# A change to a kernel

A Trainium2 kernel in raw Bass. Each change is traced through the code before it is run; then its result is given, and at the end why.

## The inputs

From the reference program:

~~~python
D_MODEL = 1024
BATCH = 1
SEQ = 512
DEPTH = 1
FOX_HEADS = 4
FOX_HEAD_DIM = D_MODEL // 16
RET_HEADS = 4
RET_HEAD_DIM = D_MODEL // 16
GDN_HEADS = 4
GDN_HEAD_DIM = D_MODEL // 8
FOX_WIDTH = FOX_HEADS * FOX_HEAD_DIM
RET_WIDTH = RET_HEADS * RET_HEAD_DIM
GDN_WIDTH = GDN_HEADS * GDN_HEAD_DIM
D_MIX = FOX_WIDTH + RET_WIDTH + GDN_WIDTH
Q_BLOCK = 128
RET_CHUNK = 128
GDN_CHUNK = 64
CONV_WIDTH = 4
RET_ANGLE_BASE = 10000.0
N_GROUPS = 4
EXPERTS_PER_GROUP = 8
TOP_K_EXPERTS = 2
EXPERT_FF = D_MODEL // 4
NORM_EPS = 1e-6
IN_SPLITS = (FOX_WIDTH, FOX_WIDTH, FOX_WIDTH, FOX_HEADS,
             RET_WIDTH, RET_WIDTH, RET_WIDTH, RET_WIDTH,
             GDN_WIDTH, GDN_WIDTH, GDN_WIDTH, GDN_WIDTH, GDN_HEADS, GDN_HEADS)
D_IN = sum(IN_SPLITS)
kernel_name = "hybrid_fox_retnet_gdn_hmoe"
F32 = jnp.float32
~~~

The reference program's inputs, by name, type and shape:

~~~text
x: float32 [1, 512, 1024]
norm1_w: float32 [1, 1024]
w_in: float32 [1, 1024, 3852]
fox_forget_bias: float32 [1, 4]
gdn_conv_w: float32 [1, 4, 1536]
gdn_a_log: float32 [1, 4]
gdn_dt_bias: float32 [1, 4]
gdn_norm_w: float32 [1, 128]
w_out: float32 [1, 1024, 1024]
norm2_w: float32 [1, 1024]
router_group_w: float32 [1, 1024, 4]
router_group_b: float32 [1, 4]
router_expert_w: float32 [1, 1024, 32]
router_expert_b: float32 [1, 4, 8]
expert_w1: float32 [1, 4, 8, 1024, 256]
expert_w3: float32 [1, 4, 8, 1024, 256]
expert_w2: float32 [1, 4, 8, 256, 1024]
final_norm_w: float32 [1024]
~~~

## The kernel

This version passes the check below. Parts that the changes do not touch are left out, as marked.

~~~python
from contextlib import ExitStack
import math
import numpy as np
import concourse.bass as bass
from concourse import mybir
F32 = mybir.dt.float32
F32R = mybir.dt.float32r
I32 = mybir.dt.int32
U32 = mybir.dt.uint32
ACT = mybir.ActivationFunctionType
ALU = mybir.AluOpType
AX_X = mybir.AxisListType.X
P = 128
D = 1024
S = 512
T = S // P
KC = D // P
HK = KC // 2
NH = 4
HD = 64
GW = NH * P
EPS = 1e-6
NG = 4
EG = 8
NE = NG * EG
FF = 256
CAP = 64
PAIRS = NE // 2
NEG = -1e30
LEVELS = 6
FQ, FK, FV, FFG = 0, 256, 512, 768
RQ, RK, RV, RG = 772, 1028, 1284, 1540
GQ, GK, GV, GZ, GA, GB = 1796, 2308, 2820, 3332, 3844, 3848
WMAX = 260
GROUPS = [("n", "zb", GZ + 260, 260), ("n", "fv", FV, 260),
# ... lines 36 to 39 left out
GIDX = {g[1]: i for i, g in enumerate(GROUPS)}
NIN = len(GROUPS)
NOUT = 4
GR_IN = 2 * NIN
GR = GR_IN + 2 * NOUT
AFTER = {g: [] for g in range(GR_IN)}
# ... lines 46 to 63 left out
FOX = [(u // T, u % T) for u in range(NH * T)]
KSTEPS = len(FOX) + 2
WS = {3 * n: n for n in range(1, T)}
OO = {3 * n + 1: n for n in range(T)}
RS = {3 * n + 2: n for n in range(NH)}
RO = {3 * n + 3: n for n in range(NH)}
MT = [2, 3, 0, 1, 4, 5, 6, 7]
PW = [S - j * P for j in range(T)]
POFF = [sum(PW[:j]) for j in range(T)]
def tensor_orders():
# ... lines 74 to 121 left out
    for n in range(NOUT):
        a += [("y", NIN + n, t) for t in range(T)]
    b += [("hT", 0), ("hT", 1), ("lgT",)] + [("hT", c) for c in range(2, KC)] + [("lg",), ("rank",)]
    return a, b
ORDER_A, ORDER_B = tensor_orders()
BANK = {}
for _base, _order in ((0, ORDER_A), (4, ORDER_B)):
    _uses, _at, _held = [0] * 4, 0, None
    for _name in _order:
        if _at % 4 == _held:
# ... lines 132 to 138 left out
CONST = {}
_at = 0
for _name, _n in [("ident", P), ("eps", 1), ("eps128", 1), ("ones", P), ("iota", CAP), ("tok1", T), ("thr", 8),
                  ("desc", NE), ("gdesc", NG), ("rankm", P), ("tri", P), ("strict", P), ("negmask", P), ("nM1", P),
                  ("cos", T * 32), ("sin", T * 32), ("nM", LEVELS * P), ("dm", NH * S)]:
    CONST[_name] = (_at, _n)
    _at += _n
NCONST = _at
NSTAY = CONST["tri"][0]
def constant_table():
    c = np.zeros((P, NCONST), np.float32)
    def put(name, v):
        a, n = CONST[name]
        c[:, a:a + n] = np.asarray(v, np.float32).reshape(P, n)
    r = np.arange(P)
    row, col = r[:, None], r[None, :]
    put("tri", row <= col)
    put("rankm", row < col)
# ... lines 157 to 167 left out
    for h in range(NH):
        rel = np.arange(S)[None, :] - row
        dm.append(np.where(rel >= 0, np.exp(np.maximum(rel, 0) * math.log1p(-(2.0 ** (-5 - h)))), 0.0) * HD ** -0.5)
    put("dm", np.stack(dm, 1))
    lin = (np.arange(HD // 2, dtype=np.float32) / np.float32(HD // 2 - 1)).astype(np.float32)
    inv = (np.float32(1.0) / np.power(np.float32(10000.0), lin).astype(np.float32)).astype(np.float32)
    pos = (np.arange(T)[None, :] * P + row).astype(np.float32)
    ang = (pos[:, :, None] * inv[None, None, :]).astype(np.float32).astype(np.float64)
    put("cos", np.cos(ang))
    put("sin", np.sin(ang))
    put("iota", np.tile(np.arange(CAP), (P, 1)))
    put("tok1", pos + 1)
    put("thr", np.tile(np.arange(8) * CAP, (P, 1)))
    put("desc", np.tile(NE - np.arange(NE), (P, 1)))
    put("gdesc", np.tile(NG - np.arange(NG), (P, 1)))
    put("eps", np.full((P, 1), EPS))
    put("eps128", np.full((P, 1), EPS * P))
    return c
def build(nc, consts, x, n1w, w_in, foxb, convw, alog, dtb, gnw, w_out, n2w, rgw, rgb, rew, reb,
          ew1, ew3, ew2, fnw, out):
    KB = 1024
    BASE = 16512
# ... lines 190 to 192 left out
    RM = R2 + 29 * KB
# ... lines 194 to 199 left out
    with ExitStack() as ctx:
        def at(name, shape, offset, dt=F32):
            return nc.alloc_sbuf_tensor_at(name, shape, dt, offset=BASE + offset)
        def sem(name):
            return ctx.enter_context(nc.semaphore(name))
        arena = ctx.enter_context(nc.sbuf_tensor("arena", [P, (229344 - BASE) // 4 - 16], F32))
        CT = at("CT", [P, NCONST], C0)
        def const(name, *dims):
            a, n = CONST[name]
            v = CT[:, a:a + n]
            return v if not dims else v.rearrange(dims[0], **dims[1])
        tri, ident, strict, negmask = const("tri"), const("ident"), const("strict"), const("negmask")
        ones, eps = const("ones"), const("eps")
        nM = const("nM", "p (l n) -> p l n", dict(l=LEVELS))
        dm = const("dm", "p (h n) -> p h n", dict(h=NH))
# ... lines 215 to 218 left out
        PDT = at("PDT", [P, 4], q0 + 32)
        PAL = at("PAL", [P, 4], q0 + 64)
        PFB = at("PFB", [P, 4], q0 + 96)
        PRB = at("PRB", [P, NG + NE], q0 + 128)
        PCW = at("PCW", [P, 4, 12], q0 + 288)
        PGN = at("PGN", [P, P], q0 + 480)
        assert q0 + 480 + 512 <= R1
        hHi = at("hHi", [P, KC, S], R1, F32R)
        hLo = at("hLo", [P, KC, S], R1 + 16 * KB, F32R)
        gsz = HK * WMAX * 4
        raw = [at(f"raw{i}", [P, HK, WMAX], R2 + i * gsz) for i in range(3)]
# ... lines 230 to 253 left out
        PT = [at(f"PT{i}", [P, T, P], R9 + (16 + 2 * i) * KB) for i in range(2)]
        small = at("small", [P, 1024], R9 + 16 * KB)
        attnT = at("attnT", [P, T, NH, P], R5)
        def pair(name, slot):
            return [at(f"{name}{i}", [P, NH, P], R4 + (slot * 2 + i) * 2 * KB) for i in range(2)]
# ... lines 259 to 276 left out
        def sml(a, n):
            return small[:, a:a + n]
        GAB = sml(0, 32).rearrange("p (t n) -> p t n", t=T)
        FFT = sml(32, 16).rearrange("p (t n) -> p t n", t=T)
# ... lines 281 to 288 left out
        pb = [ctx.enter_context(nc.psum_tensor(f"bank{i}", [P, 512], F32)) for i in range(8)]
# ... lines 290 to 313 left out
        def psum(name):
            return pb[BANK[name][0]]
        def wait_full(e, name):
            b, n = BANK[name]
            e.wait_ge(full[b], n + 1)
        def release(ins, name):
            return ins.then_inc(free[BANK[name][0]], 1)
        tcol = {"v0": 8, "v1": 10, "k0": 4, "k1": 6, "q0": 0, "q1": 2}
        CONVN = {"v0": 0, "v1": 2, "k0": 4, "k1": 6, "q0": 8, "q1": 10}
        x2 = at("x2", [P, T, D], R3)
        SLOT = [113 * KB, 65 * KB, 17 * KB]
        W13_AT = [SLOT[0], SLOT[1] + 16 * KB, SLOT[2]]
        W2_AT = [SLOT[0] + 32 * KB, SLOT[1], SLOT[2] + 32 * KB]
        x2T = at("x2T", [P, KC, S], R3 + 16 * KB)
        sqj = at("sqj", [P, 256], R3 + 32 * KB)
        h2 = at("h2", [P, T, D], R3 + 16 * KB)
        rtA = at("rtA", [P, 1024], R3 + 32 * KB)
        n2b = at("n2b", [P, D], 161 * KB)
        rtB = at("rtB", [P, 1024], R3 + 36 * KB)
        fnb = at("fnb", [P, D], SLOT[0] + 36 * KB)
        rw = at("rw", [P, KC, NG + NE], R3 + 40 * KB)
        n2p = at("n2p", [P, KC], R3 + 40 * KB + KC * (NG + NE) * 4)
        lgs = at("lgs", [P, S], R3 + 38 * KB)
        assert R3 + 40 * KB + KC * (NG + NE + 1) * 4 <= 229344 - BASE
        w13 = [at(f"w13_{i}", [P, 2, 2, KC * FF], W13_AT[i]) for i in range(3)]
        w2 = [at(f"w2_{i}", [P, 2, 2 * D], W2_AT[i]) for i in range(3)]
        xT = at("xT", [P, KC, P], 161 * KB)
        xg = [at(f"xg{i}", [P, D], R3 + (16 + 4 * i) * KB) for i in range(3)]
        oy0 = C0 + -(-NSTAY * 4 // 32) * 32
        oy = [at(f"oy{i}", [P, D], oy0 + 4 * i * KB) for i in range(3)]
        assert oy0 + 12 * KB <= q0
        sa = at("sa", [P, FF], R3 + 28 * KB)
        hid = at("hid", [P, 2, P], R3 + 29 * KB)
        hidT = at("hidT", [P, 2, P], R3 + 30 * KB)
        sel = at("sel", [P, T, 2, CAP], R3 + 36 * KB)
        selw = at("selw", [P, T, 2, CAP], R3 + 38 * KB)
        emp = at("emp", [P, 1], R3 + 31 * KB)
        dst_i = [at(f"dst{i}", [P, 1], R3 + 31 * KB + 32 * (i + 1), I32) for i in range(3)]
        tok_i = [at(f"tok{i}", [P, 1], R3 + 31 * KB + 32 * (i + 4), I32) for i in range(3)]
        dsts = at("dsts", [P, PAIRS], R3 + 31 * KB + 256, I32)
        yt = [at(f"yt{i}", [P, 2, D], SLOT[0] + 8 * KB * i) for i in range(T)]
        jk = at("jk", [P, D], SLOT[0] + 32 * KB)
        rv4 = lambda a, n, w: (rtA if n == 0 else rtB)[:, a:a + T * w].rearrange("p (t n) -> p t n", t=T)
        Wt, rank, oh1, oh2, LG = rv4(0, 0, NE), rv4(128, 0, NE), rv4(256, 0, NE), rv4(384, 0, NE), rv4(512, 0, NG + NE)
        r1 = lambda i: rtA[:, 656 + 4 * i:660 + 4 * i]
        gm, gmx, gsum, gp, m1, m2, mm1, e2, den, gate0, gate1, ss2, r2, ssf, rf = (r1(i) for i in range(15))
        ssp = rtA[:, 740:756]
        Mc = rtA[:, 760:760 + (T + 1) * NE]
        cmax = rtA[:, 720:721]
        npf = rtA[:, 721:722]
        npi = at("npi", [P, 1], R3 + 32 * KB + 4 * 736, I32)
        ml, t32, M32, ge = rv4(0, 1, NE), rv4(128, 1, NE), rv4(256, 1, NE), rv4(384, 1, NG)
        goh, gd, pen, t8 = rv4(400, 1, NG), rv4(416, 1, NG), rv4(432, 1, NG), rtB[:, 448:456]
        h2d = nc.dram_tensor("h2d", [S, D], F32, kind="Internal")
        yd = nc.dram_tensor("yd", [2 * S, D], F32, kind="Internal")
        w1v = ew1[0].rearrange("g e (p c) f -> (g e) p (c f)", c=KC)
        w3v = ew3[0].rearrange("g e (p c) f -> (g e) p (c f)", c=KC)
        w2v = ew2[0].rearrange("g e (p c) d -> (g e) p (c d)", c=2)
        outv = out[0].rearrange("(t p) d -> t p d", p=P)
        s_n2 = sem("s_n2"); s_rw = sem("s_rw"); ss2_done = sem("ss2_done"); h2_done = sem("h2_done"); s_h2d = sem("s_h2d")
        h2p_done = sem("h2p_done"); h2s_done = sem("h2s_done"); rw_ready = sem("rw_ready"); lg_used = sem("lg_used"); ssp_done = sem("ssp_done"); ssp_sum = sem("ssp_sum"); r2_done = sem("r2_done")
        rexp_in = sem("rexp_in"); rexp_done = sem("rexp_done")
        m_done = sem("m_done"); route_done = sem("route_done")
        slots_freed = sem("slots_freed")
        w13_full = [sem(f"w13_full{i}") for i in range(3)]
        w2_full = [sem(f"w2_full{i}") for i in range(3)]
        sel_ready = sem("sel_ready"); idx_full = sem("idx_full"); idx_ready = sem("idx_ready"); gathered = [sem(f"gathered{i}") for i in range(3)]
        xt_full = sem("xt_full"); xt_ready = sem("xt_ready"); up_full = sem("up_full"); sa_ready = sem("sa_ready"); loop_self = sem("loop_self"); next_rank = sem("next_rank"); pool_step = sem("pool_step")
        hid_ready = sem("hid_ready"); ht_full = sem("ht_full"); ht_ready = sem("ht_ready")
        oyA = sem("oyA"); oyB = sem("oyB"); scattered = [sem(f"scattered{i}") for i in range(3)]; s_fn = sem("s_fn")
        s_y = [sem(f"s_y{t}") for t in range(T)]
        acc_done = sem("acc_done"); ssf_done = sem("ssf_done"); fin_done = sem("fin_done")
        def turned_view(a):
            return a.rearrange("q (c p) -> q p c", c=KC)
        def plain_view(a):
            return a.rearrange("q (p c) -> q p c", c=KC)
        def passes(e, unit, start=None, stop=None):
            e.wait_ge(route_done, 1)
            n = e.value_load(npi[0:1, 0:1], min_val=1, max_val=S // CAP)
            with e.Fori(0, n) as p:
                def of(i, s):
                    n0, n12 = p * 6 + i, p * 5 + i
                    return p * PAIRS + i * 3 + s, i * 3 + s, s, n12 if s else n0, n0 + 1 if s == 2 else n12
                if start is not None:
                    start(p)
                with e.Fori(0, 4) as i:
                    for s in range(3):
                        unit(*of(i, s), True, True)
                unit(*of(4, 0), True, True)
                unit(*of(4, 1), False, True)
                unit(*of(4, 2), False, True)
                unit(*of(5, 0), False, False)
                if stop is not None:
                    stop(p)
        block = ctx.enter_context(nc.Block())
        @block.sync
        def _(sp):
            for t in range(T):
                sp.dma_start(X0[:, t, :], x[0, t * P:(t + 1) * P, :]).then_inc(s_x[t], 16)
                if t == 0:
                    sp.dma_start(CT[:, 0:NSTAY], consts[:, 0:NSTAY]).then_inc(s_const, 16)
                    sp.dma_start(n1b[:, :], n1w[0:1, :].broadcast_to([P, D])).then_inc(s_n1, 16)
            def granule(g):
                if g >= 3:
                    sp.wait_ge(wlo_done, g - 2)
                if g < GR_IN:
                    _, _, c0, w = GROUPS[g // 2]
                    src = w_in[0]
                else:
                    c0, w = 256 * ((g - GR_IN) // 2), 256
                    src = w_out[0]
                k0 = (g % 2) * HK * P
                sp.dma_start(raw[g % 3][:, :, 0:w],
                             src[k0:k0 + HK * P, c0:c0 + w].rearrange("(c p) n -> p c n", p=P)
                             ).then_inc(raw_full[g % 3], 16)
            for g in range(3):
                granule(g)
            sp.dma_start(CT[:, NSTAY:], consts[:, NSTAY:]).then_inc(s_const2, 16)
            for g in range(3, GR_IN + 4):
                granule(g)
            sp.wait_ge(mixg_done, NH)
            for t in range(T):
                sp.dma_start(x2[:, t, :], x[0, t * P:(t + 1) * P, :]).then_inc(s_x2, 16)
            sp.dma_start(n2p[:, :], n2w[0].rearrange("(c p) -> p c", p=P),
                         allow_slow_non_contiguous=True).then_inc(s_rw, 16)
            sp.dma_start(rw[:, :, 0:NG], rgw[0].rearrange("(c p) g -> p c g", p=P)).then_inc(s_rw, 16)
            sp.dma_start(rw[:, :, NG:], rew[0].rearrange("(c p) g -> p c g", p=P)).then_inc(s_rw, 16)
            def pick(q):
                return bass.ds(q * 2, 2) if not isinstance(q, int) else slice(2 * q, 2 * q + 2)
            def load_w1(q, s):
                sp.dma_start(w13[s][:, :, 0, :], w1v[pick(q)].rearrange("e p n -> p e n")).then_inc(w13_full[s], 16)
            def load_w3(q, s):
                sp.dma_start(w13[s][:, :, 1, :], w3v[pick(q)].rearrange("e p n -> p e n")).then_inc(w13_full[s], 16)
            def load_w2(q, s):
                sp.dma_start(w2[s][:, :, :], w2v[pick(q)].rearrange("e p n -> p e n")).then_inc(w2_full[s], 16)
            def load(U, q, s, behind=3):
                sp.wait_ge(up_full, U - behind + 2)
                load_w1(q, s)
                load_w3(q, s)
                sp.wait_ge(slots_freed, U + 4 - behind)
                load_w2(q, s)
            granule(GR_IN + 4)
            sp.wait_ge(slots_freed, 1)
            load_w1(0, 0)
            granule(GR_IN + 5)
            load_w3(0, 0)
            sp.dma_start(n2b[:, :], n2w[0:1, :].broadcast_to([P, D])).then_inc(s_n2, 16)
            granule(GR_IN + 6)
            load_w2(0, 0)
            granule(GR_IN + 7)
            sp.wait_ge(hlo_done, 2 * T + KC)
            load_w1(1, 1)
            load_w3(1, 1)
            sp.wait_ge(slots_freed, 3)
            load_w2(1, 1)
            load_w1(2, 2)
            for t in range(T):
                if t < T // 2:
                    sp.wait_ge(h2_done, t + 1)
                else:
                    sp.wait_ge(h2p_done, t - T // 2 + 1)
                sp.dma_start(h2d.ap()[t * P:(t + 1) * P, :], h2[:, t, :]).then_inc(s_h2d, 16)
            load_w3(2, 2)
            load_w2(2, 2)
            sp.wait_ge(route_done, 1)
            n = sp.value_load(npi[0:1, 0:1], min_val=1, max_val=S // CAP)
            with sp.Fori(0, n) as p:
                with sp.Fori(1, 5) as i:
                    for s in range(3):
                        load(p * PAIRS + i * 3 + s, i * 3 + s, s)
                load(p * PAIRS + 15, 15, 0)
                with sp.If(p + 1 < n):
                    for s in range(3):
                        load(p * PAIRS + PAIRS + s, s, s, 1 if s == 0 else 3)
            for s in range(3):
                sp.wait_ge(scattered[s], n * (96 if s == 0 else 80) + 16)
            for t in range(T):
                sp.dma_start(yt[t][:, :, :], yd.ap().rearrange("(k t p) d -> t p k d", k=2, p=P)[t]).then_inc(s_y[t], 16)
                if t == 0:
                    sp.dma_start(fnb[:, :], fnw.rearrange("(a d) -> a d", a=1).broadcast_to([P, D])).then_inc(s_fn, 16)
            for t in range(T):
                sp.wait_ge(fin_done, t + 1)
                sp.dma_start(outv[t], x2[:, t, :]).then_inc(s_out, 16)
            sp.wait_ge(s_out, 16 * T)
        @block.tensor
        def _(pe):
            order = {0: list(ORDER_A), 1: list(ORDER_B)}
            def begin(name):
                b, n = BANK[name]
                assert order[b // 4].pop(0) == name, name
                if n:
                    pe.wait_ge(free[b], n)
                return pb[b]
            def end(ins, name):
                ins.then_inc(full[BANK[name][0]], 1)
            def granule(g):
                pe.wait_ge(wlo_done, g + 1)
                half = g % 2
                n = g // 2
                hi, lo = whi[g % 2], wlo[g % 2]
                kind, w = ("n", 256) if g >= GR_IN else (GROUPS[n][0], GROUPS[n][3])
                for b in range(T if kind == "n" else 2):
# ... lines 516 to 519 left out
                    for c in range(HK):
# ... lines 521 to 531 left out
                        for i, (l, r) in enumerate(terms):
                            m = pe.matmul(o, l, r, start=(kc == 0 and i == 0), stop=(kc == KC - 1 and i == 2),
                                          skip_group_check=True)
                    if half == 1:
# ... lines 536 to 544 left out
            def four(name, f):
                ps = begin(name)
                for h in range(NH):
                    o = ps[:, h * P:(h + 1) * P]
                    m = f(h, o)
                end(m, name)
            def mm(o, l, r):
                return pe.matmul(o, l, r, start=True, stop=True)
# ... lines 553 to 703 left out
            for c in MT:
# ... lines 705 to 710 left out
                four(("mT", c), lambda t, o: pe.transpose(o, mix[:, t, c * P:(c + 1) * P], ident))
            pe.wait_ge(hlo_done, 2 * T + KC)
            def turn_x2(n):
                for c in (2 * n, 2 * n + 1):
                    pe.wait_ge(x2_done, T * (n + 1))
                    four(("hT", c), lambda t, o: pe.transpose(o, x2[:, t, c * P:(c + 1) * P], ident))
            def logits(n):
                ps = begin(("lgT",)) if n == 0 else psum(("lgT",))
                if n == 0:
                    pe.wait_ge(rw_ready, 1)
                for c in (2 * n, 2 * n + 1):
                    b, used = BANK[("hT", c)]
                    pe.wait_ge(free[b], used + 1)
                    m = pe.matmul(ps[0:NG + NE, :], rw[:, c, :], x2T[:, c, :], start=(c == 0), stop=(c == KC - 1),
                                  skip_group_check=True)
                if n < NOUT - 1:
                    m.then_inc(lg_used, 1)
                else:
                    end(m, ("lgT",))
# ... lines 730 to 752 left out
            def indices(U):
                pe.wait_ge(sel_ready, U + 1)
                pe.wait_ge(idx_ready, U + 1)
                for t in range(T):
                    m = pe.matmul(pb[0][:, 0:1], selw[:, t, :, :], ones[:, 0:1], start=(t == 0), stop=(t == T - 1))
                m.then_inc(idx_full, 1)
            def turn(U, s, use):
                pe.wait_ge(gathered[s], use * 16 + 16)
                pe.wait_ge(xt_ready, U + 1)
                for c in range(KC):
                    m = pe.transpose(pb[1 + c // 4][:, (c % 4) * P:(c % 4 + 1) * P], xg[s][:, c * P:(c + 1) * P], ident)
                m.then_inc(xt_full, 1)
            def start(p):
                indices(p * PAIRS)
                indices(p * PAIRS + 1)
                turn(p * PAIRS, 0, p * 6)
                indices(p * PAIRS + 2)
            def unit(U, q, s, use, nuse, ahead, more):
                if ahead:
                    indices(U + 3)
                pe.wait_ge(xt_ready, U + 2)
                pe.wait_ge(w13_full[s], use * 32 + 32)
                pe.wait_ge(hid_ready, U + 1)
                for c in range(KC):
                    for e in range(2):
                        r = slice(e * CAP, (e + 1) * CAP)
                        m = pe.matmul(pb[3][r, :], xT[:, c, r], w13[s][:, e, :, c * FF:(c + 1) * FF],
                                      start=(c == 0), stop=(c == KC - 1), skip_group_check=True)
                m.then_inc(up_full, 1)
                if more:
                    turn(U + 1, (s + 1) % 3, nuse)
                pe.wait_ge(hid_ready, U + 2)
                pe.wait_ge(ht_ready, U + 1)
                for c in range(2):
                    m = pe.transpose(pb[4][:, c * P:(c + 1) * P], hid[:, c, :], ident)
                m.then_inc(ht_full, 1)
                pe.wait_ge(ht_ready, U + 2)
                pe.wait_ge(w2_full[s], use * 16 + 16)
                pe.wait_ge(oyA, U + 1)
                pe.wait_ge(oyB, U + 1)
                for n in range(2):
                    for c in range(2):
                        for e in range(2):
                            r = slice(e * CAP, (e + 1) * CAP)
                            m = pe.matmul(pb[5 + n][r, :], hidT[:, c, r],
                                          w2[s][:, e, c * D + n * 512:c * D + (n + 1) * 512],
                                          start=(c == 0), stop=(c == 1), skip_group_check=True)
                m.then_inc(slots_freed, 1)
            passes(pe, unit, start)
        def weight_high(e, g):
            w = 256 if g >= GR_IN else GROUPS[g // 2][3]
            e.wait_ge(raw_full[g % 3], 16 * (g // 3 + 1))
            if g >= 2:
                e.wait_ge(gran_used, g - 1)
            e.activation(whi[g % 2][:, :, 0:w], raw[g % 3][:, :, 0:w], ACT.Copy).then_inc(whi_done, 1)
        @block.scalar
        def _(act):
            cnt = [0]
            def link(ins):
                cnt[0] += 1
                ins.then_inc(act_self, 1)
                act.wait_ge(act_self, cnt[0])
            act.dma_start(PW48[:, :], convw[0].rearrange("k (b p) -> (k b) p", p=P)).then_inc(s_cw, 16)
            for dst, src in ((PDT[:, :], dtb[0:1, :].broadcast_to([P, 4])),
                             (PAL[:, :], alog[0:1, :].broadcast_to([P, 4])),
                             (PFB[:, :], foxb[0:1, :].broadcast_to([P, 4])),
# ... lines 819 to 823 left out
            for t in range(T):
                act.wait_ge(s_x[t], 16)
                link(act.activation(junk[:, :], X0[:, t, :], ACT.Square, accum_out=ssx[:, t:t + 1]))
                act.activation(ssx[:, t:t + 1], ssx[:, t:t + 1], ACT.Sqrt, scale=1.0 / D, bias=eps).then_inc(ssx_done, 1)
            weight_high(act, 0)
            weight_high(act, 1)
# ... lines 830 to 837 left out
            def evac(n):
                kind, what, _, w = GROUPS[n]
                if kind == "n":
# ... lines 841 to 858 left out
                    act.wait_ge(free[BANK[name][0]], BANK[name][1] + 1)
                    act.sem_inc(y_copied, 1) if what not in ("zb", "za", "rg") else act.sem_inc(z_in, 1)
                elif what in ("fq", "fk"):
                    for b in range(2):
# ... lines 863 to 867 left out
                else:
                    for b in range(2):
# ... lines 870 to 883 left out
                        else:
                            dst = (kT if what[0] == "k" else qT)[:, h, :]
                        act.activation(dst, cacc[i % 2][:, :], ACT.Silu).then_inc(silu_done, 1)
            def task(k):
                if k[0] == "evac":
# ... lines 889 to 906 left out
                elif k[0] == "ss" and k[1] == 1:
                    act.wait_ge(ss_read, 2)
                    act.activation(rks, ssk, ACT.Sqrt, bias=eps)
                    act.activation(rqs[:, :], ssq, ACT.Sqrt, scale=float(P), bias=const("eps128")).then_inc(root_done, 1)
                elif k[0] == "prep":
# ... lines 912 to 946 left out
            act.wait_ge(z_in, 3)
            act.activation(mix[:, :, 256:D], mix[:, :, 256:D], ACT.Silu).then_inc(silu2_done, 1)
            for i in range(4):
                name = ("rT", i)
# ... lines 951 to 955 left out
            for k in range(KSTEPS):
# ... lines 957 to 992 left out
                if k == 16:
                    act.wait_ge(ssr_done, 2)
                    act.activation(ssx4, ssx4, ACT.Sqrt, scale=1.0 / HD, bias=eps).then_inc(rtr_done, 1)
                    act.activation(ssn, ssn, ACT.Sqrt, scale=1.0 / P, bias=eps).then_inc(rtr_done, 1)
            for c in MT:
                name = ("mT", c)
                wait_full(act, name)
                act.activation(hHi[:, c, :], psum(name)[:, :], ACT.Copy).then_inc(hhi_done, 1)
            def squares_and_columns(n):
                for t in range(T):
                    act.wait_ge(x2_done, T * n + t + 1)
                    link(act.activation(sqj[:, :], x2[:, t, n * 256:(n + 1) * 256], ACT.Square,
                                        accum_out=ssp[:, 4 * t + n:4 * t + n + 1]))
                if n == NOUT - 1:
                    act.sem_inc(ssp_done, 1)
                for c in (2 * n, 2 * n + 1):
                    name = ("hT", c)
                    wait_full(act, name)
                    release(act.activation(x2T[:, c, :], psum(name)[:, :], ACT.Copy), name)
            for j in range(2 * NOUT):
                if j + 2 < 2 * NOUT:
                    weight_high(act, GR_IN + j + 2)
                if j and j % 2 == 0:
                    squares_and_columns(j // 2 - 1)
            squares_and_columns(NOUT - 1)
            act.wait_ge(ssp_sum, 1)
            act.activation(ss2, ss2, ACT.Sqrt, scale=1.0 / D, bias=eps).then_inc(ss2_done, 1)
            name = ("lgT",)
            wait_full(act, name)
            release(act.activation(lgs[0:NG + NE, :], psum(name)[0:NG + NE, :], ACT.Copy), name)
            act.wait_ge(r2_done, 1)
            for t in range(T // 2, T):
                act.activation(turned_view(h2[:, t, :]), plain_view(x2[:, t, :]), ACT.Copy,
                               scale=r2[:, t:t + 1]).then_inc(h2s_done, 1)
            act.wait_ge(rexp_in, 1)
            act.activation(gd, gd, ACT.Exp).then_inc(rexp_done, 1)
            act.wait_ge(rexp_in, 2)
            act.activation(e2, mm1, ACT.Exp).then_inc(rexp_done, 1)
            def turned(U):
                act.wait_ge(xt_full, U + 2)
                act.wait_ge(up_full, U + 1)
                act.activation(xT[:, 0:4, :], pb[1][:, :].rearrange("p (c n) -> p c n", n=P), ACT.Copy)
                act.activation(xT[:, 4:8, :], pb[2][:, :].rearrange("p (c n) -> p c n", n=P), ACT.Copy).then_inc(xt_ready, 1)
            def unit(U, q, s, use, nuse, ahead, more):
                act.wait_ge(up_full, U + 2)
                act.activation(sa[:, :], pb[3][:, 0:FF], ACT.Silu).then_inc(sa_ready, 1)
                if more:
                    turned(U + 1)
                act.wait_ge(ht_full, U + 2)
                act.activation(hidT[:, :, :], pb[4][:, 0:2 * P].rearrange("p (c n) -> p c n", n=P), ACT.Copy).then_inc(ht_ready, 1)
                act.wait_ge(slots_freed, U + 4)
                act.wait_ge(scattered[s], use * 16 + 16)
                act.activation(oy[s][:, 512:D], pb[6][:, :], ACT.Copy).then_inc(oyB, 1)
            passes(act, unit, lambda p: turned(p * PAIRS))
            for t in range(T):
                act.wait_ge(acc_done, t + 1)
                act.activation(jk[:, :], yt[t][:, 0, :], ACT.Square, accum_out=ssf[:, t:t + 1]).then_inc(ssf_done, 1)
                act.wait_ge(ssf_done, 2 * t + 1)
                act.activation(ssf[:, t:t + 1], ssf[:, t:t + 1], ACT.Sqrt, scale=1.0 / D, bias=eps).then_inc(ssf_done, 1)
        @block.gpsimd
        def _(pool):
            cnt = [0]
            def link(ins):
                cnt[0] += 1
                ins.then_inc(pool_self, 1)
                pool.wait_ge(pool_self, cnt[0])
            def weight_low(g):
                w = 256 if g >= GR_IN else GROUPS[g // 2][3]
                pool.wait_ge(whi_done, g + 1)
                pool.tensor_tensor(wlo[g % 2][:, :, 0:w], raw[g % 3][:, :, 0:w], whi[g % 2][:, :, 0:w].bitcast(F32),
                                   ALU.subtract).then_inc(wlo_done, 1)
            def bc(m):
                return m.unsqueeze(1).broadcast_to([P, NH, P])
            weight_low(0)
            weight_low(1)
            def squares(k):
                for h in range(NH):
                    n = NH * k + h
                    pool.wait_ge(silu_done, NH + n + 1)
                    if k:
                        wait_full(pool, ("ss", 0))
                    src = (kT if k == 0 else qT)[:, h, :]
                    pool.tensor_tensor(nrm[n % 4][:, :], src, src, ALU.mult).then_inc(sq_done, 1)
# ... lines 1076 to 1093 left out
                    rotary(rk, 2)
            def rotary(r, n):
                pool.wait_ge(y_copied, n + 1)
                v = r[:, :, :].rearrange("p t (h s n) -> p t h s n", h=NH, s=2)
                t1, t2 = v[:, :, :, 0, :], v[:, :, :, 1, :]
                co = cosT.unsqueeze(2).broadcast_to([P, T, NH, 32])
                si = sinT.unsqueeze(2).broadcast_to([P, T, NH, 32])
                if n == 2:
                    pool.wait_ge(rot_done, 1)
                pool.tensor_tensor(rtmp[0][:, :, :, :], t1, co, ALU.mult)
                pool.tensor_tensor(rtmp[1][:, :, :, :], t2, si, ALU.mult)
                pool.tensor_tensor(rtmp[2][:, :, :, :], t1, si, ALU.mult)
                link(pool.tensor_tensor(rtmp[3][:, :, :, :], t2, co, ALU.mult))
                pool.tensor_tensor(t1, rtmp[0][:, :, :, :], rtmp[1][:, :, :, :], ALU.subtract)
                pool.tensor_tensor(t2, rtmp[2][:, :, :, :], rtmp[3][:, :, :, :], ALU.add).then_inc(rot_done, 1)
            for g in range(GR_IN):
                weight_low(g + 2)
                for k in AFTER[g]:
                    task(k)
            pool.wait_ge(silu2_done, 1)
            for t in range(T):
                m4 = mix[:, t, GW:D].rearrange("p (h n) -> p h n", h=NH)
                j = pool.tensor_tensor(m4, m4, bc(PGN[:, :]), ALU.mult)
            j.then_inc(zg_done, 1)
            for t in range(T):
                pool.wait_ge(og_done, t + 1)
                pool.tensor_tensor(gsq[t][:, :, :], kbg[:, t, :, :], kbg[:, t, :, :], ALU.mult).then_inc(sqr_done, 1)
            pool.wait_ge(oret_done, NH)
            pool.tensor_tensor(osq[:, :, :], oret[:, :, :], oret[:, :, :], ALU.mult).then_inc(sqr_done, 1)
            for g in range(GR_IN, GR - 2):
                weight_low(g + 2)
                if g == GR_IN + 2:
                    pool.wait_ge(s_rw, 48)
                    pool.tensor_tensor(rw[:, :, :], rw[:, :, :], n2p[:, :].unsqueeze(2).broadcast_to([P, KC, NG + NE]),
                                       ALU.mult).then_inc(rw_ready, 1)
            pool.wait_ge(s_n2, 16)
            for t in range(T // 2, T):
                pool.wait_ge(h2s_done, t - T // 2 + 1)
                pool.tensor_tensor(turned_view(h2[:, t, :]), turned_view(h2[:, t, :]), plain_view(n2b[:, :]),
                                   ALU.mult).then_inc(h2p_done, 1)
            pool.wait_ge(s_h2d, 16 * T)
            def gather(U, s, turned):
                pool.wait_ge(idx_ready, U + 2)
                pool.wait_ge(xt_full, turned + 1)
                pool.sem_inc(pool_step, 1)
                pool.indirect_dma_start(xg[s][:, :], None, h2d.ap()[:, :],
                                        bass.IndirectOffsetOnAxis(ap=tok_i[s][:, 0:1].bitcast(U32), axis=0),
                                        bounds_check=S - 1, oob_is_err=False).then_inc(gathered[s], 16)
            def unit(U, q, s, use, nuse, ahead, more):
                if ahead:
                    gather(U + 3, s, U + 1)
                pool.wait_ge(oyA, U + 2)
                pool.wait_ge(oyB, U + 2)
                pool.sem_inc(pool_step, 1)
                pool.indirect_dma_start(yd.ap()[:, :],
                                        bass.IndirectOffsetOnAxis(ap=dst_i[s][:, 0:1].bitcast(U32), axis=0),
                                        oy[s][:, :], None, bounds_check=2 * S - 1, oob_is_err=False).then_inc(scattered[s], 16)
            pool.wait_ge(route_done, 1)
            for k in range(3):
                pool.dma_start(oy[k][:, 0:KC], fnw.rearrange("(p c) -> p c", c=KC)).then_inc(scattered[k], 16)
            def start(p):
                for k in range(3):
                    gather(p * PAIRS + k, k, p * PAIRS)
            passes(pool, unit, start)
        @block.vector
        def _(dve):
            cnt = [0]
            def link(ins):
                cnt[0] += 1
                ins.then_inc(dve_self, 1)
                dve.wait_ge(dve_self, cnt[0])
            def v4(name):
                return psum(name)[:, :].rearrange("p (h n) -> p h n", h=NH)
            dve.wait_ge(s_n1, 16)
            for t in range(T):
                dve.wait_ge(ssx_done, t + 1)
                link(dve.reciprocal(rx[:, t:t + 1], ssx[:, t:t + 1]))
                dve.scalar_tensor_tensor(out=X0[:, t, :], in0=X0[:, t, :], scalar=rx[:, t:t + 1], in1=n1b[:, :],
                                         op0=ALU.mult, op1=ALU.mult).then_inc(xn_done, 1)
            for t in range(T):
                for i in range(2):
                    name = ("xT", t, i)
                    dve.wait_ge(hhi_done, 2 * t + i + 1)
                    tk = slice(t * P, (t + 1) * P)
                    cs = slice(4 * i, 4 * i + 4)
                    j = dve.tensor_tensor(hLo[:, cs, tk], psum(name)[:, :].rearrange("p (c n) -> p c n", n=P),
                                          hHi[:, cs, tk].bitcast(F32), ALU.subtract)
                    release(j, name)
                    dve.wait_ge(free[BANK[name][0]], BANK[name][1] + 1)
                    dve.sem_inc(hlo_done, 1)
            def evac(n):
                kind, what, _, _ = GROUPS[n]
                if what not in CONVN:
                    return
                for b in range(2):
# ... lines 1189 to 1202 left out
            def gates():
                dve.wait_ge(y_copied, 1)
                dve.wait_ge(z_in, 1)
                dve.wait_ge(s_par, 16 * 6)
                dtv = PDT[:, :].unsqueeze(1).broadcast_to([P, T, 4])
                fbv = PFB[:, :].unsqueeze(1).broadcast_to([P, T, 4])
                dve.tensor_tensor(z8[:, :, 0:4], GAB[:, :, 0:4], dtv, ALU.add)
                link(dve.tensor_tensor(hv[:, :, 4:8], FFT, fbv, ALU.add))
                link(dve.tensor_scalar(z8[:, :, 4:8], hv[:, :, 4:8], -1.0, None, ALU.mult))
                dve.scalar_tensor_tensor(out=az, in0=z8, scalar=-1.0, in1=z8, op0=ALU.mult, op1=ALU.max).then_inc(gexp_in, 1)
                dve.wait_ge(gexp_done, 1)
                link(dve.tensor_scalar(dd, e8, 2.0, None, ALU.add))
                link(dve.reciprocal(sv, dd))
                link(dve.tensor_tensor(sv, sv, e8, ALU.mult))
                link(dve.tensor_tensor(qv, sv, sv, ALU.mult))
                link(dve.tensor_scalar(hv, qv, 1.0 / 17, None, ALU.mult))
                for c in (15, 13, 11, 9, 7, 5, 3):
                    link(dve.scalar_tensor_tensor(out=hv, in0=hv, scalar=1.0 / c, in1=qv, op0=ALU.add, op1=ALU.mult))
                link(dve.scalar_tensor_tensor(out=hv, in0=hv, scalar=1.0, in1=sv, op0=ALU.add, op1=ALU.mult))
                link(dve.tensor_scalar(sp8, z8, 0.0, None, ALU.max))
                link(dve.scalar_tensor_tensor(out=sp8, in0=hv, scalar=2.0, in1=sp8, op0=ALU.mult, op1=ALU.add))
                link(dve.tensor_scalar(eb, eb, 1.0, None, ALU.add))
                dve.reciprocal(beta, eb)
                t3 = lambda a: a.rearrange("p (t n) -> p t n", t=T)
                link(dve.tensor_tensor(t3(gg), sp8[:, :, 0:4], ea.unsqueeze(1).broadcast_to([P, T, 4]), ALU.mult))
                dve.tensor_scalar(t3(lf), sp8[:, :, 4:8], -1.0, None, ALU.mult)
                dve.tensor_scalar(gg, gg, -1.0, None, ALU.mult).then_inc(gates_done, 1)
            def task(k):
                if k[0] == "evac":
# ... lines 1232 to 1234 left out
                elif k[0] == "gcum":
                    wait_full(dve, k)
                    dve.tensor_copy(cum, psum(k)[:, 0:48]).then_inc(cum_done, 1)
                    dve.wait_ge(cum_done, 1)
                    dve.tensor_scalar(c8, cum[:, 32:48], -float(HD ** 0.5), None, ALU.mult).then_inc(cum_done, 1)
                    release(dve.tensor_tensor(tl, cum[:, 16:32], cum[:, 0:16], ALU.subtract), k)
                    dve.wait_ge(free[BANK[k][0]], BANK[k][1] + 1)
# ... lines 1242 to 1310 left out
                    def update(name, dst, in1, op, s):
                        wait_full(dve, name)
                        release(dve.tensor_tensor(dst, v4(name), in1, op), name)
                        b, n = BANK[name]
                        dve.wait_ge(free[b], n + 1)
                        dve.sem_inc(s, 1)
# ... lines 1317 to 1328 left out
            for k in range(KSTEPS):
                if k < 16:
# ... lines 1331 to 1343 left out
                    dve.wait_ge(free[BANK[name][0]], BANK[name][1] + 1)
                    dve.tensor_scalar(nmx[:, k:k + 1], mx[:, k:k + 1], -float(HD ** -0.5), None, ALU.mult).then_inc(sx_ready, 1)
                if k in WS:
                    n = WS[k]
# ... lines 1348 to 1388 left out
                if k >= 2:
# ... lines 1390 to 1393 left out
                    link(dve.reciprocal(ri[:, u:u + 1], rs[:, u:u + 1]))
                    j = dve.tensor_scalar(mix[:, t, h * HD:(h + 1) * HD], psum(name)[:, 0:HD], ri[:, u:u + 1], None, ALU.mult)
                    release(j, name)
                    dve.wait_ge(free[BANK[name][0]], BANK[name][1] + 1)
# ... lines 1398 to 1432 left out
            dve.sem_inc(slots_freed, 2)
            dve.wait_ge(ssp_done, 1)
            dve.tensor_reduce(ss2, ssp.rearrange("p (t n) -> p t n", t=T), AX_X, ALU.add).then_inc(ssp_sum, 1)
            dve.wait_ge(ss2_done, 1)
            dve.reciprocal(r2, ss2).then_inc(r2_done, 1)
            dve.wait_ge(r2_done, 1)
            dve.wait_ge(s_n2, 16)
            dve.wait_ge(lg_used, T // 2)
            for t in range(T // 2):
                dve.scalar_tensor_tensor(out=turned_view(h2[:, t, :]), in0=plain_view(x2[:, t, :]), scalar=r2[:, t:t + 1],
# ... lines 1443 to 1449 left out
            def top(src, desc, mx_, one, scratch, n):
                b = lambda a: a.unsqueeze(2).broadcast_to([P, T, n])
                link(dve.tensor_reduce(mx_, src, AX_X, ALU.max))
                link(dve.tensor_tensor(scratch, src, b(mx_), ALU.is_equal))
                link(dve.tensor_tensor(scratch, scratch, desc.unsqueeze(1).broadcast_to([P, T, n]), ALU.mult))
                link(dve.tensor_reduce(gmx, scratch, AX_X, ALU.max))
                link(dve.tensor_tensor(one, scratch, b(gmx), ALU.is_equal))
# ... lines 1457 to 1485 left out
            dve.wait_ge(rexp_done, 2)
            link(dve.tensor_scalar(den, e2, 1.0, None, ALU.add))
            link(dve.reciprocal(den, den))
            link(dve.tensor_tensor(gate0, gp, den, ALU.mult))
# ... lines 1490 to 1493 left out
            link(dve.tensor_reduce(cmax, psum(name)[:, T * NE:(T + 1) * NE], AX_X, ALU.max))
            link(dve.tensor_scalar(t8, const("thr"), cmax, None, ALU.is_lt))
            link(dve.tensor_reduce(npf, t8, AX_X, ALU.add))
            for one_ahead in (idx_full, idx_ready, xt_full, xt_ready, up_full, hid_ready, ht_full, ht_ready, oyA, oyB):
                dve.sem_inc(one_ahead, 1)
            dve.tensor_copy(npi[:, :], npf).then_inc(route_done, 1)
            def entries(U, q, s, turned):
                dve.wait_ge(idx_full, U + 1)
                ev = lambda a: a[:, :, bass.ds(q * 2, 2)] if not isinstance(q, int) else a[:, :, 2 * q:2 * q + 2]
                b = lambda a: ev(a).unsqueeze(3).broadcast_to([P, T, 2, CAP])
                it = const("iota").unsqueeze(1).broadcast_to([P, 2 * T, CAP]).rearrange("p (t e) n -> p t e n", t=T)
# ... lines 1505 to 1510 left out
                dve.wait_ge(xt_full, turned + 1)
                dve.tensor_scalar(tok_i[s][:, :], col(dsts, q), (S - 1) | (4 * S), None, ALU.bitwise_and).then_inc(idx_ready, 1)
            def link2(ins, n):
                ins.then_inc(loop_self, 1)
                dve.wait_ge(loop_self, n)
            def col(a, q):
                return a[:, bass.ds(q, 1)] if not isinstance(q, int) else a[:, q:q + 1]
            def unit(U, q, s, use, nuse, ahead, more):
                if ahead:
                    entries(U + 3, q + 3, s, U + 1)
                dve.wait_ge(sa_ready, U + 1)
                dve.wait_ge(ht_full, U + 1)
                v = lambda a: a.rearrange("q (p c) -> q p c", c=2)
                dve.tensor_tensor(hid[:, :, :].rearrange("q c p -> q p c"), v(sa[:, :]), v(pb[3][:, FF:2 * FF]),
                                  ALU.mult).then_inc(hid_ready, 1)
                dve.wait_ge(slots_freed, U + 4)
                dve.wait_ge(scattered[s], use * 16 + 16)
                dve.tensor_copy(dst_i[s][:, :], col(dsts, q))
                dve.tensor_copy(oy[s][:, 0:512], pb[5][:, :]).then_inc(oyA, 1)
            def stop(p):
                dve.tensor_scalar(rank, rank, -float(CAP), None, ALU.add).then_inc(next_rank, 1)
                dve.wait_ge(next_rank, p + 1)
            dve.wait_ge(s_h2d, 16 * T)
            def start(p):
                for k in range(3):
                    entries(p * PAIRS + k, k, k, p * PAIRS)
            passes(dve, unit, start, stop)
            def final_norm(t):
                dve.wait_ge(ssf_done, 2 * t + 2)
                link(dve.reciprocal(rf[:, t:t + 1], ssf[:, t:t + 1]))
                dve.scalar_tensor_tensor(out=x2[:, t, :], in0=yt[t][:, 0, :], scalar=rf[:, t:t + 1], in1=fnb[:, :],
                                         op0=ALU.mult, op1=ALU.mult).then_inc(fin_done, 1)
# ... lines 1543 to 1553 left out
_INS = ["x", "norm1_w", "w_in", "fox_forget_bias", "gdn_conv_w", "gdn_a_log", "gdn_dt_bias", "gdn_norm_w", "w_out",
        "norm2_w", "router_group_w", "router_group_b", "router_expert_w", "router_expert_b",
        "expert_w1", "expert_w3", "expert_w2", "final_norm_w"]
_OUTS = [((1, S, D), "float32")]
def kernel(**inputs):
# ... lines 1559 to 1565 left out
    args = [nc.dram_tensor("const_dram", table.shape, _mybir.dt.from_np(table.dtype), kind="ExternalInput").ap()]
    for name in _INS:
        a = _np.ascontiguousarray(inputs[name])
        arrays[f"in_{name}_dram"] = a
        args.append(nc.dram_tensor(f"in_{name}_dram", a.shape, _mybir.dt.from_np(a.dtype), kind="ExternalInput").ap())
    for i, (shape, dtype) in enumerate(_OUTS):
        dt = _mybir.dt.from_np(_np.dtype(dtype))
        args.append(nc.dram_tensor(f"out_{i}_dram", shape, dt, kind="ExternalOutput").ap())
# ... lines 1574 to 1577 left out
~~~

## The check

Each version is built for the chip and then run in the instruction-level simulator with its race detector on. The run must end, and the outputs must be finite and agree with the reference within bounds. A version can fail by a data race, a semaphore race, a deadlock, NaN or inf, wrong values, a read of memory that it has not written, or a refusal by the build. The simulator fills memory that was never written with NaN and refuses most reads of bytes that still belong to an earlier tile. The race detector takes semaphore waits and drains, with what follows from them, as order. Queue order serves between TensorE's matmuls and transposes, except in the row-tile case below; on another engine it does not order a compute instruction's write after an earlier compute instruction's read, whatever the distance. It also counts as data races, when nothing orders them, two engines on one PSUM bank and 32-partition quadrant, reads included; two matmuls from different row tiles of one tiling mode into one bank and quadrant; and two Pool instructions in which different Q7 cores both read or both write the same 16 partitions, the cores being counted from each operand's start partition. A wait on an engine's compute instruction covers its earlier compute instructions. Most reads of SBUF or PSUM bytes last written under another tensor's name are refused, padding included.

## Change 1, to the kernel above

~~~diff
--- before.py
+++ after.py
@@ -371,7 +371,7 @@
         w2v = ew2[0].rearrange("g e (p c) d -> (g e) p (c d)", c=2)
         outv = out[0].rearrange("(t p) d -> t p d", p=P)
         s_n2 = sem("s_n2"); s_rw = sem("s_rw"); ss2_done = sem("ss2_done"); h2_done = sem("h2_done"); s_h2d = sem("s_h2d")
-        h2p_done = sem("h2p_done"); h2s_done = sem("h2s_done"); rw_ready = sem("rw_ready"); lg_used = sem("lg_used"); ssp_done = sem("ssp_done"); ssp_sum = sem("ssp_sum"); r2_done = sem("r2_done")
+        h2p_done = sem("h2p_done"); pass_done = sem("pass_done"); h2s_done = sem("h2s_done"); rw_ready = sem("rw_ready"); lg_used = sem("lg_used"); ssp_done = sem("ssp_done"); ssp_sum = sem("ssp_sum"); r2_done = sem("r2_done")
         rexp_in = sem("rexp_in"); rexp_done = sem("rexp_done")
         m_done = sem("m_done"); route_done = sem("route_done")
         slots_freed = sem("slots_freed")
@@ -387,15 +387,14 @@
             return a.rearrange("q (c p) -> q p c", c=KC)
         def plain_view(a):
             return a.rearrange("q (p c) -> q p c", c=KC)
-        def passes(e, unit, start=None, stop=None):
+        def passes(e, unit, start, stop=None):
             e.wait_ge(route_done, 1)
+            start(0)
             n = e.value_load(npi[0:1, 0:1], min_val=1, max_val=S // CAP)
             with e.Fori(0, n) as p:
                 def of(i, s):
                     n0, n12 = p * 6 + i, p * 5 + i
                     return p * PAIRS + i * 3 + s, i * 3 + s, s, n12 if s else n0, n0 + 1 if s == 2 else n12
-                if start is not None:
-                    start(p)
                 with e.Fori(0, 4) as i:
                     for s in range(3):
                         unit(*of(i, s), True, True)
@@ -405,6 +404,9 @@
                 unit(*of(5, 0), False, False)
                 if stop is not None:
                     stop(p)
+                e.sem_inc(pass_done, 1)
+                with e.If(p + 1 < n):
+                    start(p + 1)
         block = ctx.enter_context(nc.Block())
         @block.sync
         def _(sp):
@@ -474,6 +476,7 @@
                     sp.wait_ge(h2p_done, t - T // 2 + 1)
                 sp.dma_start(h2d.ap()[t * P:(t + 1) * P, :], h2[:, t, :]).then_inc(s_h2d, 16)
             load_w3(2, 2)
+            sp.wait_ge(gathered[0], 16)
             load_w2(2, 2)
             sp.wait_ge(route_done, 1)
             n = sp.value_load(npi[0:1, 0:1], min_val=1, max_val=S // CAP)
@@ -1028,6 +1031,7 @@
             act.activation(gd, gd, ACT.Exp).then_inc(rexp_done, 1)
             act.wait_ge(rexp_in, 2)
             act.activation(e2, mm1, ACT.Exp).then_inc(rexp_done, 1)
+            act.activation(PDT[0:1, 0:1], eps[0:1, :], ACT.Silu)
             def turned(U):
                 act.wait_ge(xt_full, U + 2)
                 act.wait_ge(up_full, U + 1)
@@ -1126,6 +1130,8 @@
                     pool.wait_ge(s_rw, 48)
                     pool.tensor_tensor(rw[:, :, :], rw[:, :, :], n2p[:, :].unsqueeze(2).broadcast_to([P, KC, NG + NE]),
                                        ALU.mult).then_inc(rw_ready, 1)
+            for k in range(3):
+                pool.dma_start(oy[k][:, 0:KC], fnw.rearrange("(p c) -> p c", c=KC)).then_inc(scattered[k], 16)
             pool.wait_ge(s_n2, 16)
             for t in range(T // 2, T):
                 pool.wait_ge(h2s_done, t - T // 2 + 1)
@@ -1148,9 +1154,6 @@
                 pool.indirect_dma_start(yd.ap()[:, :],
                                         bass.IndirectOffsetOnAxis(ap=dst_i[s][:, 0:1].bitcast(U32), axis=0),
                                         oy[s][:, :], None, bounds_check=2 * S - 1, oob_is_err=False).then_inc(scattered[s], 16)
-            pool.wait_ge(route_done, 1)
-            for k in range(3):
-                pool.dma_start(oy[k][:, 0:KC], fnw.rearrange("(p c) -> p c", c=KC)).then_inc(scattered[k], 16)
             def start(p):
                 for k in range(3):
                     gather(p * PAIRS + k, k, p * PAIRS)
~~~

### Trace

1. The diff, hunk by hunk.
 - Names: a new semaphore `pass_done`.
 - `passes`: `start` becomes mandatory; `start(0)` moves ahead of `value_load`; the call at the loop top goes; the tail gains `e.sem_inc(pass_done, 1)` and `with e.If(p + 1 < n): start(p + 1)`.
 - SP: `sp.wait_ge(gathered[0], 16)` between `load_w3(2, 2)` and `load_w2(2, 2)`.
 - ACT: one `Silu` from `eps[0:1, :]` into `PDT[0:1, 0:1]`, after the second `rexp_done`.
 - Pool: the three fill DMAs into `oy[k][:, 0:KC]`, counting `scattered[k]`, move up from after `route_done` to before `pool.wait_ge(s_n2, 16)`; one `route_done` wait is removed.

2. `passes`, order of work. All four callers give a `start`: PE, ACT (the lambda), Pool and DVE. Old order per engine: `route_done`, load n, start(0), units of pass 0, stop(0), start(1), and so on. New order: `route_done`, start(0), load n, units of pass 0, stop(0), `pass_done`, start(1) if 1 < n. With n=1 the `If` is skipped, so start ran once in both versions. With n=3 the middle trip p=1 ends in start(2), and p=2 ends with 3<3 false. The numbers agree: start(p+1) uses U=(p+1)*16, and `turn` uses (p+1)*6, the same values the next trip used to pass.

3. Does `start(0)` work with a plain integer? On DVE `entries(0, 0, 0, 0)` takes integer q, which `ev` and `col` already handled. On PE `turn(0, 0, 0)` waits `gathered[0]` 16 and `xt_ready` 1. `col` is defined before the `passes(dve, ...)` call. The `If(p + 1 < n)` form is the one SP uses inside its own loop.

4. Can the later `value_load` see a spoiled `npi`? `npi` lies at R3+32K+2944, inside the range of `rtA` (R3+32K to R3+36K). Start writes `xg` (R3+16K to R3+28K), `xT` (161K), `sel`/`selw` (R3+36K to R3+40K), and `tok`/`dsts` (R3+31K and up). `Wt` and `rank` sit in words 0 to 255 of `rtA`, while `npi` is word 736; `ssp` begins at 740. Part of `entries` is left out, but its printed outputs miss word 736, and those same instructions already ran between loads and uses by different engines. Each engine still waits `route_done` before loading.

5. Does start(0) block before a load that something else needs? PE `indices(0)` needs `sel_ready` 1 and `idx_ready` 1; the latter is the DVE head start of 1. DVE `entries(0)` then raises `idx_ready` to 2, having needed `xt_full` 1, also a head start. Pool's gather 0 needs `idx_ready` 2 and `xt_full` 1. PE `turn(0)` needs `gathered[0]` 16 and `xt_ready` 1, and raises `xt_full` to 2. ACT `turned(0)` needs `xt_full` 2 and `up_full` 1. None of these needs n, so no cycle arises.

6. In the tail, does start(p+1) meet the updated rank? `stop(p)` subtracts CAP from `rank` and waits `next_rank` p+1 before `pass_done` and the `If`. That is the same sequence as before.

7. `pass_done` is raised by four engines and no line waits on it. There is no wait on it that mixed increments could meet; `pool_step` likewise has no printed wait. This `sem_inc` only counts, and no wait takes it as a data claim, so the rule about increments that are not completion signals does no harm here.

8. SP's wait: is there a cycle through `load_w2(2, 2)`? `gathered[0]` 16 needs Pool past `s_h2d` 64; SP issued all four `h2d` stores earlier. It also needs `route_done`, whose inputs (`rw`, `n2b`, `w_out` granules) SP issued earlier too. The w2 of slot 2 is first needed by unit U=2. Gather 0 precedes every unit, so nothing ahead of the wait needs what follows it.

9. Can SP's wait be met by mixed increments? The second gather on `gathered[0]` is U=3, which waits `xt_full` ≥ 2, and that comes from `turn(0)` after `gathered[0]` reached 16. So the first 16 come from one DMA alone. The DMA page of the Trainium skill warns that two DMAs in flight on one semaphore can fill a count early; here they are never both in flight. No memory depends on this wait: `load_w2(2, 2)` writes bytes already cleared by `slots_freed` 3 and by the waits ahead of it.

10. The ACT warm-up. Operands are SBUF [1,1] on partition 0, fp32, legal for ScalarE. `eps` is in the first NSTAY columns, still CT bytes. `PDT` was loaded by an ACT DMA and read by DVE in `gates()` after `s_par`. Is ACT's write ordered after that read? ACT has just waited `rexp_in` 2, raised by a compute instruction in the routing part of DVE, far behind `gates()` on the same engine; a wait on a compute instruction covers that engine's earlier compute instructions. No printed line reads `PDT` after `gates()`. Does a later tensor cover it? `PDT` is at q0+32, `oy0 + 12 * KB <= q0` keeps `oy` below it, and R1 begins above. The `Silu` also belongs before `unit`, which uses it.

11. The moved fills, bytes. NSTAY = 128+1+1+128+64+4+8+32+4+128 = 498 words, 1992 bytes; `oy0` = C0+2016, i.e. word 504 of CT. The fills cover 8 words each: 504–511 (`tri`, columns 6–13), 1528–1535 (`nM` spans 1266–2033), 2552–2559 (`dm` spans 2034–4081). So they overwrite constants under another name, now earlier than `route_done`.

12. Are all reads of `tri`, `nM` and `dm` finished by then? The last weight_low before the fills is `weight_low(GR - 1)`, at g = GR-3, waiting `whi_done` GR. ACT issues `weight_high(GR - 1)` at j=5, after its `for c in MT` loop in which it waited `("mT", c)` for all eight c. PE makes those from the whole of `mix`, all three mixers. The products using `tri` (decay sums), `nM` (GDN levels) and `dm` (retention) feed `mix`, so their reads precede the transposes. Pool also waited `s_rw` 48, issued by SP after `mixg_done`. Semaphore chains, not queue order, give this.

13. Is there a reader of those three between that point and `route_done`? The routing code printed uses `desc`, `thr`, `iota`, `ones`, `ident` and `eps`, all under word 498. The `("rank",)` matmul is in left-out lines; `rankm`, `row < col`, is placed among the kept constants, which serves that use. This part rests on unseen lines.

14. The fills against later use of `oy`: DVE and ACT wait `scattered[s]` ≥ use*16+16 before writing `oy[s]`, so the fill has landed. The first scatter waits `oyA`/`oyB` ≥ 2, hence comes after the fill, and SP's final `n * 96 + 16` (or 80) still counts one fill each. The removed `route_done` wait is repeated at the head of `passes`, before any gather.

15. Weighing. No count, name or operand found at fault. The riskiest new access is the early fill over `tri`, `nM` and `dm`; it is closed by `pool.wait_ge(whi_done, g + 1)` at GR, behind ACT's wait for every `("mT", c)`. What remains open is a left-out late reader of those constants. The forecast is a pass.

Verdict before the run: it passes the check (chance of passing: 86 in 100).

### Result

The version passed the check.

## Why change 1 passed

A near version failed with a data race:

~~~text
RaceCondition: Single-core race (core 0)
WRITE(rtA_128) without proper synchronization with prior op WRITE(sqj_126) which is Activation instruction #264, but this WRITE is only synchronized with Activation instructions through #259.
Prior Instruction I-4443 : ACT Activation out=[dt.float32@sqj_126_set:[[256, 1], [1, 1]]] in=[dt.float32@CT_49_set+128:[[4082, 1], [1, 1]], 0, 1, 0] func=ActivationFunctionType.Silu 
[cut]
~~~

From that version to this one:

~~~diff
--- before.py
+++ after.py
@@ -372,5 +372,5 @@
         outv = out[0].rearrange("(t p) d -> t p d", p=P)
         s_n2 = sem("s_n2"); s_rw = sem("s_rw"); ss2_done = sem("ss2_done"); h2_done = sem("h2_done"); s_h2d = sem("s_h2d")
-        h2p_done = sem("h2p_done"); h2s_done = sem("h2s_done"); rw_ready = sem("rw_ready"); lg_used = sem("lg_used"); ssp_done = sem("ssp_done"); ssp_sum = sem("ssp_sum"); r2_done = sem("r2_done")
+        h2p_done = sem("h2p_done"); pass_done = sem("pass_done"); h2s_done = sem("h2s_done"); rw_ready = sem("rw_ready"); lg_used = sem("lg_used"); ssp_done = sem("ssp_done"); ssp_sum = sem("ssp_sum"); r2_done = sem("r2_done")
         rexp_in = sem("rexp_in"); rexp_done = sem("rexp_done")
         m_done = sem("m_done"); route_done = sem("route_done")
@@ -405,4 +405,5 @@
                 if stop is not None:
                     stop(p)
+                e.sem_inc(pass_done, 1)
                 with e.If(p + 1 < n):
                     start(p + 1)
@@ -1031,5 +1032,5 @@
             act.wait_ge(rexp_in, 2)
             act.activation(e2, mm1, ACT.Exp).then_inc(rexp_done, 1)
-            act.activation(sqj[0:1, 0:1], eps[0:1, :], ACT.Silu)
+            act.activation(PDT[0:1, 0:1], eps[0:1, :], ACT.Silu)
             def turned(U):
                 act.wait_ge(xt_full, U + 2)
~~~

The easiest place to break was the new ACT `Silu`: it carries no `then_inc`, so nothing can wait on it directly. Its target therefore has to be memory that nobody touches afterwards until some later covered ACT instruction.

The near version wrote `sqj[0:1, 0:1]`. `sqj` and `rtA` both start at `R3 + 32 * KB`, so that word is also column 0 of `Wt`, a view of `rtA`. The message names a write of `rtA` synchronized with ACT only through instruction 259, while the `Silu` is 264. The partner instruction is not named; likely it is a routing write on DVE. Even a wait on `rexp_done` 2 would not cover the `Silu`, which follows that increment.

This version writes `PDT[0:1, 0:1]`, at `q0 + 32`. Its printed reader is `gates()`, and ACT's `act.wait_ge(rexp_in, 2)` comes behind that on DVE. `assert oy0 + 12 * KB <= q0` keeps `oy` below it and `assert q0 + 480 + 512 <= R1` keeps it below `R1`.

The deciding rule, from the check and the message, is that a write and another engine's access to overlapping bytes need order through semaphore waits or drains, with what follows from them. The early fill over `tri`, `nM` and `dm` is held by `pool.wait_ge(whi_done, g + 1)`, behind ACT's wait on every `("mT", c)`.

On a chip. No chip run of this version is shown, and a pass in the simulator leaves that open.

The trace in hindsight. The forecast was right. Step 10 decided it: it asked who reads `PDT` before and after, and whether `oy` or `R1` reaches it. Recounted: NSTAY 498 words, fills at 504, 1528 and 2552, `dm` ending at 4081, `weight_low(GR - 1)` waiting `whi_done` GR, and totals of 96 or 80 plus 16 per slot all hold. Step 12 guessed from names that the products of `tri`, `nM` and `dm` feed `mix`, and step 13 rested on left-out routing lines; the pass settles for the checker that no late reader trips it. Step 4 rested partly on left-out `entries` lines. The trace ranked the fill above the `Silu`; the near run shows the `Silu` target was the place that broke.

To carry over. When a change adds a warm-up instruction without an increment, check every name that shares the bytes of its dummy output for a later write on another engine; waits on increments issued before it do not cover it.
